# A change to a kernel

A Trainium2 kernel in raw Bass. Each change is traced through the code before it is run; then its result is given, and at the end why.

## The inputs

From the reference program:

~~~python
D_MODEL = 2048
BATCH = 1
SEQ = 256
DEPTH = 1
MIX_WIDTH = D_MODEL
DIFF_WIDTH = MIX_WIDTH // 2
MLA_WIDTH = MIX_WIDTH - DIFF_WIDTH
DH_DIFF = 64
DV_DIFF = 2 * DH_DIFF
H_DIFF = DIFF_WIDTH // DV_DIFF
QK_NOPE = 128
QK_ROPE = 64
QK_HEAD = QK_NOPE + QK_ROPE
V_MLA = 128
H_MLA = MLA_WIDTH // V_MLA
Q_LORA = 512
KV_LORA = 256
ROPE_THETA = 10000.0
D_FF = ((8 * D_MODEL + 3 * 256 - 1) // (3 * 256)) * 256
REL_BUCKETS = 32
REL_MAX_DIST = 128
Q_BLOCK = 128
EPS = 1e-6
Q_DIFF_COLS = H_DIFF * 2 * DH_DIFF
K_DIFF_COLS = H_DIFF * 2 * DH_DIFF
V_DIFF_COLS = H_DIFF * DV_DIFF
IN_COLS = Q_DIFF_COLS + K_DIFF_COLS + V_DIFF_COLS + Q_LORA + KV_LORA + QK_ROPE
MIX_WIDTH_2 = D_MODEL
GROUP_WIDTH = MIX_WIDTH_2 // 4
HEAD_DIM = 128
N_HEADS_PER_MIXER = GROUP_WIDTH // HEAD_DIM
CHUNK = 128
SHORT_CONV = 3
CONFORMER_CONV = 31
POOL_WINDOWS = (2, 4, 8, 16)
POOL_GROUP = GROUP_WIDTH // len(POOL_WINDOWS)
D_FF_2 = ((8 * D_MODEL // 3 + 255) // 256) * 256
PLE_DIM = 256
def setup_inputs(seed=0):
    out = dict(first_inputs(seed))
    for name, value in second_inputs(seed + 1).items():
        if name != "x":
            out[name + "_2"] = value
    return out
def setup_inputs(seed=0):
    import zlib
    import numpy as np
    out = dict(_drawn_inputs(seed))
    spreads = {}
    factors = {'g_norm1': 8.0,
     'g_q_diff': 8.0,
     'g_k_diff': 8.0,
     'lambda_vecs': 8.0,
     'g_subln': 24.021,
     'g_q_a': 8.0,
     'g_kv_a': 8.0,
     'g_q_mla': 8.0,
     'g_k_mla': 8.0,
     'g_norm2': 7.48,
     'sgu_ln_g_2': 49.6,
     'sgu_ln_b_2': 200.0,
     'sgu_b_2': 37.192,
     'cf_conv_b_2': 86.373,
     'cf_ln_g_2': 200.0,
     'cf_ln_b_2': 200.0,
     'norm_ple_g_2': 200.0,
     'norm_mix_g_2': 5.242,
     'pool_w_2': 3.689,
     'pool_scale_2': 8.0,
     'norm_ffn_g_2': 8.0,
     'p_2': 8.0,
     'w_ple_gate_2': 8.0,
     'w_ple_proj_2': 8.0}
    for name, (base, spread) in spreads.items():
        noise = np.random.default_rng([zlib.crc32(name.encode()), seed]).standard_normal(out[name].shape)
        drawn = base * np.exp(spread * noise) if base else spread * noise
        out[name] = __import__('jax').numpy.asarray(drawn.astype(out[name].dtype))
    for name, factor in factors.items():
        out[name] = (out[name] * factor).astype(out[name].dtype)
    return out
~~~

## The kernel

This version passes the check below. Parts that the changes do not touch are left out, as marked.

~~~python
import math
from contextlib import ExitStack
import concourse.bass as bass
import numpy as np
from concourse import mybir
F32 = mybir.dt.float32
F32R = mybir.dt.float32r
I32 = mybir.dt.int32
ALU = mybir.AluOpType
ACT = mybir.ActivationFunctionType
AX = mybir.AxisListType
P = 128
S = 256
TT = S // P
D = 2048
KT = D // P
NW = 512
PK = 2
UP = KT // PK
DFF = 5632
FFN_STEPS = DFF // NW
RAW, SPLIT, ADA = 6, 3, 4
HEADS = 8
DH = 64
NOPE, ROPE, QK = 128, 64, 192
VW = 128
# ... lines 27 to 32 stand in the diff
POOL_WINDOWS = (2, 4, 8, 16)
def rel_onehot():
# ... lines 35 to 59 left out
    first, n = {}, 0
    for name, size in sizes:
        first[name] = n
        n += size
    return first, n
FIRST, PIECES = stages()
IN1_ORDER = (6, 7)
IN2_ORDER = (5, 6, 0, 1, 2, 3, 4, 7)
def build(nc, io):
    with ExitStack() as ctx:
        def sem(name):
            return ctx.enter_context(nc.semaphore(name))
        base = 16512
        def at(name, kb, shape, dt=F32):
            return nc.alloc_sbuf_tensor_at(name, shape, dt, offset=base + int(kb * 1024))
# ... lines 75 to 81 left out
        gate = at("gate", 100, [P, D])
        ident = at("ident", 108, [P, P])
        ones = at("ones", 108.5, [P, P])
        col_a = at("col_a", 109, [P, P])
# ... lines 86 to 88 left out
        c_act = at("c_act", 110.5625, [P, KT])
# ... lines 90 to 92 left out
        gain2 = at("gain2", 110.8125, [P, KT])
        shift2 = at("shift2", 110.875, [P, KT])
# ... lines 95 to 102 left out
        rope_k = at("rope_k", 112, [P, TT, ROPE])
        gq_rope = at("gq_rope", 112.5, [P, ROPE])
# ... lines 105 to 110 stand in the diff
        cq_hi = at("cq_hi", 176.75, [P, 4, S], F32R)
        cq_lo = at("cq_lo", 180.75, [P, 4, S], F32R)
# ... lines 113 to 129 left out
        pe_t = at("pe_t", 193, [P, 2, 2, S])
        mixed = at("mixed", 197, [P, 2, TT, S])
# ... lines 132 to 143 stand in the diff
        z = at("z", 130, [P, TT, 4096])
        part = at("part", 16, [P, 2, 4, S])
# ... lines 146 to 161 left out
        final_g = at("final_g", 100, [P, D])
        result = at("result", 154, [P, TT, D])
        ps = ctx.enter_context(nc.psum_tensor("ps", [P, 8, NW], F32))
        rel_dram = nc.dram_tensor("rel_dram", (HEADS, P, 2 * S), F32, kind="Internal").ap()
# ... lines 166 to 172 stand in the diff
        small_landed, x_landed, consts_ready = sem("small_landed"), sem("x_landed"), sem("consts_ready")
        gate_landed = sem("gate_landed")
        step = sem("step")
        sumsq_act, rstd_ready, y_scaled = sem("sumsq_act"), sem("rstd_ready"), sem("y_scaled")
        c_ready, c_tanh_ready = sem("c_ready"), sem("c_tanh_ready")
        lam_ready, lam_exp = sem("lam_ready"), sem("lam_exp")
        rel_ready, rel_stored = sem("rel_ready"), sem("rel_stored")
        qkv_read, squares = sem("qkv_read"), sem("squares")
        lat_ready, qk_ready, mla_ready = sem("lat_ready"), sem("qk_ready"), sem("mla_ready")
        heads_turned, heads_copied, logits_done = sem("heads_turned"), sem("heads_copied"), sem("logits_done")
        maxes, exps_done, mix_ready = sem("maxes"), sem("exps_done"), sem("mix_ready")
        mix_turned, mix_copied, pv_done, pv_read = sem("mix_turned"), sem("mix_copied"), sem("pv_done"), sem("pv_read")
        bias_landed = [sem("bias_landed0"), sem("bias_landed1")]
        bias_used = sem("bias_used")
        tanh_done, hidden_ready, hidden_turned = sem("tanh_done"), sem("hidden_ready"), sem("hidden_turned")
        hid_hi_ready, hid_lo_ready = sem("hid_hi_ready"), sem("hid_lo_ready")
        out_landed = sem("out_landed")
        y_ready, sub_ready = sem("y_ready"), sem("sub_ready")
        pool_step, silu_step = sem("pool_step"), sem("silu_step")
        x_ready = sem("x_ready")
# ... lines 193 to 203 left out
        ada_view = io["w_ada"].rearrange("(k p) n -> p k n", p=P)
        def sp_block2(sp, piece):
# ... lines 206 to 222 left out
            def before_ffn2():
                sp.wait_ge(x_ready, 3)
                sp.dma_start(p_rows[:, :, :], io["p_2"].rearrange("b (t p) c -> p (b t) c", p=P)
                             if len(io["p_2"].shape) == 3 else io["p_2"].rearrange("(t p) c -> p t c", p=P)).then_inc(p_landed, 16)
                sp.dma_start(final_g[:, :], bass.AP(io["final_norm_g_2"].tensor, 0, [[0, P], [1, D]])).then_inc(final_landed, 16)
# ... lines 228 to 232 left out
            out = io["out"].rearrange("b (t p) d -> p (b t) d", p=P)
            for t in range(TT):
                sp.wait_ge(last_ready, t + 1)
                sp.dma_start(out[:, t, :], result[:, t, :]).then_inc(out_landed, 16)
# ... lines 237 to 242 stand in the diff
                elif m == RAW:
# ... lines 244 to 249 stand in the diff
                    slot = (f + 16 + m) % RAW
                    if m < 16:
                        piece(p, slot, (g_view, u_view)[m // UP], m % UP, bass.ds(i * NW + NW, NW))
# ... lines 253 to 258 stand in the diff
        def down(sp, p, slot, view, kt, n):
# ... lines 260 to 265 stand in the diff
                if not isinstance(p, int) or p >= RAW:
                    sp.wait_ge(pieces_used, p - RAW + 1)
                k0 = j * PK
                sp.dma_start(raw[:, slot, :, 0:width], view[:, k0:k0 + PK, cols]).then_inc(raw_landed[slot], 16)
# ... lines 270 to 297 stand in the diff
                    piece(p, p % RAW, w_view["w_q_b"], j, slice(u * NW, u * NW + NW))
                    p += 1
            for u in range(4):
                piece(p, p % RAW, w_view["w_kv_b"], 0, slice(u * NW, u * NW + NW))
                p += 1
            for m in range(RAW):
                piece(FIRST["out1"] + m, (FIRST["out1"] + m) % RAW, w_view["w_out"], m, slice(0, NW))
            sp.wait_ge(rel_stored, 16)
            for h in range(HEADS):
                if h >= 2:
                    sp.wait_ge(bias_used, h - 1)
# ... lines 309 to 317 stand in the diff
            for m in range(2 * UP, 4 * UP):
                p = FIRST["out1"] + m
                piece(p, p % RAW, w_view["w_out"], m % UP, slice(m // UP * NW, m // UP * NW + NW))
            sp_ffn(sp, piece, "ffn1", w_view["w_gate"], w_view["w_up"], w_view["w_down"])
            if STOP == 1:
                sp.wait_ge(x_ready, 2)
                sp.dma_start(io["out"].rearrange("b (t p) d -> p (b t) d", p=P), x[:, :, :]).then_inc(out_landed, 16)
                sp.wait_ge(out_landed, 16)
            else:
                sp_block2(sp, piece)
        def act_block2(env, operand_hi, sum_squares, scale_x):
            act, split, splits, split_body = env
            f = FIRST["in2"]
            act.wait_ge(x_ready, 2)
            sum_squares(3)
            scale_x(3)
            operand_hi(fm_hi, 8, AUX["in2"])
# ... lines 335 to 397 left out
        def _(act):
            counts = {"stage": 0}
            def split(p, slot, hi_slot, rounds, width=NW):
                act.wait_ge(raw_landed[slot], rounds)
                if not isinstance(p, int) or p >= SPLIT:
                    act.wait_ge(pieces_used, p - SPLIT + 1)
                act.activation(w_hi[:, hi_slot, :, 0:width], raw[:, slot, :, 0:width], ACT.Copy).then_inc(hi_ready, 1)
            def splits(a, b, width=NW):
                for p in range(a, min(b, 370 if STOP == 1 else PIECES)):
                    split(p, p % RAW, p % SPLIT, 16 * (p // RAW + 1), width)
            def split_body(i, a, body, which):
                for m in which:
                    p = a + m
                    split(i * body + p, p % RAW, p % SPLIT, i * (16 * (body // RAW)) + 16 * (p // RAW + 1))
            def operand_hi(dst, banks, first_bank):
                for k in range(banks):
                    b = counts["stage"]
                    act.wait_ge(aux_drained, first_bank + k + 1)
# ... lines 416 to 418 left out
            def sum_squares(n):
                act.activation(y[:, 0, :], x[:, 0, :], ACT.Square, accum_out=ssq[:, 0:1]).then_inc(sumsq_act, 1)
            def scale_x(n):
# ... lines 422 to 425 left out
            act_ffn_env = (act, split, splits, split_body)
# ... lines 427 to 489 left out
            def exps(n):
# ... lines 491 to 494 left out
                for c in range(comps):
                    for t in range(TT):
                        k = 2 * c + t
                        if n < HEADS:
                            src, scale = probs[:, n % 2, c, t, :], 1.0
                        else:
                            src, scale = ps[:, 2 * (n % 2), t * S:(t + 1) * S], QK ** -0.5
# ... lines 502 to 504 left out
            def copy_mix(n):
# ... lines 506 to 508 left out
                act.activation(mixed_t[:, n % 2, :, :].rearrange("p k t -> p (k t)"), ps[:, 6, :], ACT.Copy).then_inc(mix_copied, 1)
# ... lines 510 to 517 left out
            operand_hi(fm_hi, 8, AUX["mix1"])
            splits(74 + AHEAD, FIRST["ffn1"] + AHEAD)
            act.wait_ge(x_ready, 1)
            sum_squares(2)
            scale_x(2)
            operand_hi(fm_hi, 8, AUX["h2"])
            act_ffn(act_ffn_env, "ffn1", 0)
            if STOP != 1:
                act_block2(act_ffn_env, operand_hi, sum_squares, scale_x)
        def pool_block2(pool, rests, rest_loop, operand_lo):
            f = FIRST["in2"]
            pool.wait_ge(block2_landed, 5 * 16)
            pool.affine_select(out=sgu_rows[:, :, :], in_=sgu_rows[:, :, :], compare_op=ALU.is_ge, fill=0.0, base=0,
                               pattern=[[0, 4], [-1, P]], channel_multiplier=1).then_inc(sgu_masked, 1)
            operand_lo((fm_hi, fm_lo), 8)
            rests(f + AHEAD, f + 60 + AHEAD)
            for k, g in enumerate(MIX_ORDER):
                pool.wait_ge(part_hi, k + 1)
                pool.tensor_tensor(mix_lo[:, 4 * g:4 * g + 4, :], part[:, k % 2, :, :], mix_hi[:, 4 * g:4 * g + 4, :],
                                   ALU.subtract).then_inc(part_lo, 1)
                if k < 2:
                    rests(f + 60 + 2 * k + AHEAD, f + 62 + 2 * k + AHEAD)
            rests(f + 64 + AHEAD, FIRST["ffn2"] + AHEAD)
            operand_lo((fm_hi, fm_lo), 8)
            operand_lo((p_hi, p_lo), 1)
            pool_ffn(rests, rest_loop, "ffn2")
            rests(FIRST["ple_p"] + AHEAD, FIRST["ple_g"] + AHEAD)
            operand_lo((fm_hi, fm_lo), 8)
            rests(FIRST["ple_g"] + AHEAD, PIECES)
# ... lines 547 to 552 left out
        def _(pool):
            counts = {"stage": 0}
            def rest(p, slot, hi_slot, width=NW):
                pool.wait_ge(hi_ready, p + 1)
                pool.tensor_tensor(w_lo[:, slot, :, 0:width], raw[:, slot, :, 0:width], w_hi[:, hi_slot, :, 0:width],
                                   ALU.subtract).then_inc(lo_ready, 1)
            def rests(a, b, width=NW):
                for p in range(a, min(b, 370 if STOP == 1 else PIECES)):
                    rest(p, p % RAW, p % SPLIT, width)
            def rest_loop(a, n, body):
                with pool.Fori(0, n) as i:
                    for m in range(body):
                        p = a + m
                        rest(i * body + p, p % RAW, p % SPLIT)
            def operand_lo(dst, banks):
# ... lines 568 to 574 left out
            pool.memset(ident[:, :], 0.0).then_inc(pool_step, 1)
            pool.memset(ones[:, :], 1.0).then_inc(consts_ready, 1)
            pool.memset(unit_gain[:, :], 1.0).then_inc(consts_ready, 1)
            pool.wait_ge(pool_step, 1)
# ... lines 579 to 581 left out
            operand_lo((fm_hi, fm_lo), 8)
            rests(AHEAD, 8)
            rests(8, 16, 832 - NW)
            rests(16, 64 + AHEAD)
# ... lines 586 to 591 stand in the diff
            pool_ffn(rests, rest_loop, "ffn1")
            if STOP != 1:
                pool_block2(pool, rests, rest_loop, operand_lo)
        def dve_block2(env):
            dve, link, aux, rsqrt = env["dve"], env["link"], env["aux"], env["rsqrt"]
            mean_to_rstd, norm_x, operand, copy_unit = env["mean_to_rstd"], env["norm_x"], env["operand"], env["copy_unit"]
            f = FIRST["in2"]
            norm_x(3)
            operand(8, col_a[:, 112:128])
# ... lines 601 to 605 left out
            dve.tensor_copy(sgu_wt[:, :, :].rearrange("p h t -> p (h t)"), bank).then_inc(aux_drained, 1)
# ... lines 607 to 763 left out
        def dve_ffn(env, name, done, acc):
            dve, link = env["dve"], env["link"]
            f = FIRST[name]
            def silu(j, up_end, first):
                dve.wait_ge(tanh_done, j + 1)
                dve.scalar_tensor_tensor(silu_t[:, :, :], silu_t[:, :, :], 1.0, ps[:, 0:2, :], ALU.add, ALU.mult).then_inc(silu_step, 1)
# ... lines 770 to 773 left out
                dve.scalar_tensor_tensor(hidden[:, :, :], silu_t[:, :, :], 0.5, ps[:, 2:4, :], ALU.mult, ALU.mult).then_inc(hidden_ready, 1)
            def hidden_lo(n):
# ... lines 776 to 788 stand in the diff
                silu(i + done + 1, i * 24 + f + 32, False)
# ... lines 790 to 799 stand in the diff
                    for t in range(TT):
                        last = dve.tensor_tensor(y[:, t, cols], y[:, t, cols], gate[:, cols], ALU.mult)
# ... lines 802 to 805 left out
            dve.wait_ge(down_read, LEAD + 4 * (done + FFN_STEPS))
        @block.vector
        def _(dve):
            counts = {"step": 0, "aux": 0, "stage": 0}
            def link(ins):
                counts["step"] += 1
                ins.then_inc(step, 1)
                dve.wait_ge(step, counts["step"])
            def aux():
                b = counts["aux"]
                counts["aux"] += 1
                dve.wait_ge(aux_filled, b + 1)
                return ps[:, 4 + b % 4, :]
            def rsqrt(dst, src, tmp):
# ... lines 820 to 837 left out
            def operand(banks, gain, shift=None):
                for k in range(banks):
# ... lines 840 to 844 left out
                    for e in range(2):
                        kt = 2 * k + e
# ... lines 847 to 849 left out
                    last.then_inc(aux_drained, 1)
            def ada(n, slot, kt, landed, peeled=False):
                dve.wait_ge(ada_landed[slot], landed)
                c = c_act[:, kt:kt + 1] if isinstance(kt, int) else c_act[:, bass.ds(kt, 1)]
                if peeled:
                    dve.tensor_scalar(ada_acc[:, slot, :], ada_raw[:, slot, :], c, None, ALU.mult).then_inc(ada_used, 1)
                else:
                    dve.wait_ge(ada_used, n - 3)
                    dve.scalar_tensor_tensor(ada_acc[:, slot, :], ada_raw[:, slot, :], c, ada_acc[:, slot, :],
# ... lines 859 to 870 stand in the diff
            norm_x(1)
            bank = aux()
            dve.tensor_copy(col_a[:, :], bank[:, 0:P]).then_inc(c_ready, 1)
            dve.tensor_copy(col_b[:, :], bank[:, 128:203])
            link(dve.tensor_copy(col_c[:, :], bank[:, 256:256 + 4 * CONF_TAPS]))
            dve.sem_inc(aux_drained, 1)
# ... lines 877 to 879 left out
            dve.sem_inc(aux_drained, 1)
# ... lines 881 to 906 left out
            dve.tensor_tensor(shift1[:, :], bank[:, 0:KT], col_a[:, 32:48], ALU.add)
            link(dve.tensor_tensor(gain1[:, :], bank[:, KT:2 * KT], col_a[:, 48:64], ALU.add))
            dve.sem_inc(aux_drained, 1)
# ... lines 910 to 917 stand in the diff
                    copy_unit(1, 16, lambda t: lat[:, t, NW:832], 832 - NW)
# ... lines 919 to 927 left out
                last = dve.tensor_scalar(lat[:, t, NW:768], lat[:, t, NW:768], rstd[:, 2 + t:3 + t], None, ALU.mult)
# ... lines 929 to 936 stand in the diff
            dve.wait_ge(gate_landed, 16)
            for q in range(4):
# ... lines 939 to 946 stand in the diff
                                       AX.X, ALU.add))
            dve.sem_inc(qkv_read, 1)
            mean_to_rstd(64, DH)
# ... lines 950 to 1038 left out
            def read_pv(n):
                dve.wait_ge(pv_done, n + 1)
                src = ps[:, 7, 0:TT * VW].rearrange("p (t d) -> p t d", t=TT)
# ... lines 1042 to 1047 left out
            for s in range(2 * HEADS + 2):
                if s < 2 * HEADS:
                    logits(s)
                if 1 <= s <= 2 * HEADS:
                    combine(s - 1)
                if s >= 2:
# ... lines 1054 to 1060 stand in the diff
                        last = dve.tensor_tensor(sub_sq[:, t, :], y[:, t, 0:1024], y[:, t, 0:1024], ALU.mult)
                    link(last)
# ... lines 1063 to 1071 left out
            for u in range(4):
                dve.wait_ge(pieces_used, FIRST["out1"] + UP * (u + 1))
# ... lines 1074 to 1077 left out
                for t in range(TT):
                    last = dve.tensor_tensor(x[:, t, u * NW:(u + 1) * NW], x[:, t, u * NW:(u + 1) * NW], evac2[:, t, :], ALU.add)
# ... lines 1080 to 1095 stand in the diff
            if STOP != 1:
                dve_block2(env)
        def pe_block2(env, counts):
            pe, fill, turn_tiles, turn_y, product, unit = (env[k] for k in ("pe", "fill", "turn_tiles", "turn_y", "product", "unit"))
            f = FIRST["in2"]
            turn_y(3)
            pe.wait_ge(sgu_masked, 1)
            bank = fill()
            for h in range(4):
                last = pe.transpose(bank[:, h * P:(h + 1) * P], sgu_rows[:, h, :], ident[:, :])
            last.then_inc(aux_filled, 1)
# ... lines 1107 to 1142 left out
            for k in range(2):
# ... lines 1144 to 1149 left out
                last.then_inc(aux_filled, 1)
            pe.wait_ge(pooled_ready, 1)
            for k in range(2):
# ... lines 1153 to 1156 left out
                last.then_inc(aux_filled, 1)
            for u in range(4):
                unit(27 + u, mix_hi, mix_lo, KT, FIRST["out2"] + UP * u, mixers=True)
            turn_y(4)
            pe.wait_ge(p_landed, 16)
            turn_tiles(1, lambda kt, t: p_rows[:, t, kt * P:(kt + 1) * P])
            pe_ffn(env, "ffn2", FFN_STEPS, N_OUT2, counts["aux"], 35)
            for u in range(4):
                unit(N_OUT2 + u, p_hi, p_lo, 2, FIRST["ple_p"] + u, operand_after=43 if u == 0 else None)
            turn_y(5)
            for u in range(4):
                unit(N_OUT2 + 4 + u, fm_hi, fm_lo, KT, FIRST["ple_g"] + UP * u, operand_after=44 if u == 0 else None)
        def pe_ffn(env, name, done, units, aux_before, operand_after):
            pe, product = env["pe"], env["product"]
# ... lines 1171 to 1180 left out
            def turn_hidden(n):
                pe.wait_ge(hidden_ready, n)
                for k in range(4):
                    for t in range(TT):
# ... lines 1185 to 1194 stand in the diff
            with pe.Fori(0, FFN_STEPS - 1) as i:
# ... lines 1196 to 1204 stand in the diff
            def fill():
                b = counts["aux"]
                counts["aux"] += 1
                if b >= 4:
                    pe.wait_ge(aux_drained, b - 3)
                return ps[:, 4 + b % 4, :]
            def turn_tiles(banks, src):
                for k in range(banks):
# ... lines 1213 to 1216 left out
                    last.then_inc(aux_filled, 1)
            def turn_y(n):
                def src(kt, t):
# ... lines 1220 to 1224 left out
            def product(hi, lo, kts, p, banks, width=NW, like=None, operand_after=None, mixers=False):
                like = p if like is None else like
                for kt in range(kts):
                    piece = like + kt // PK
                    tile = MIX_TILES[kt] if mixers else kt
                    if mixers and kt % 4 == 0:
                        pe.wait_ge(part_lo, kt // 4 + 1)
                    if kt % PK == 0:
                        if operand_after is not None:
                            pe.wait_ge(stage_lo, operand_after + kt // 2 + 1)
                        pe.wait_ge(lo_ready, p + kt // PK + 1)
                    wh, wl = w_hi[:, piece % SPLIT, kt % PK, 0:width], w_lo[:, piece % RAW, kt % PK, 0:width]
                    for t in range(TT):
                        h, l = hi[:, tile, t * P:(t + 1) * P], lo[:, tile, t * P:(t + 1) * P]
                        for k, (a, b) in enumerate(((h, wh), (l, wh), (h, wl))):
                            last = pe.matmul(banks[t][:, 0:width], a, b, start=kt == 0 and k == 0, stop=kt == kts - 1 and k == 2)
                    if kt % PK == PK - 1:
                        last.then_inc(pieces_used, 1)
            def unit(r, hi, lo, kts, p, width=NW, operand_after=None, mixers=False):
# ... lines 1244 to 1246 left out
            def vector_columns(bank, col, group):
                acc = ada_acc[:, :, :].rearrange("p q n -> p (q n)")
                for j in range(KT):
                    k = group * D + j * P
                    last = pe.matmul(bank[:, col + j:col + j + 1], acc[:, k:k + P], ones[:, 0:1], start=True, stop=True)
                return last
            def vector_rows(group):
                for q in range(4):
                    bank = fill()
                    acc = ada_acc[:, :, :].rearrange("p q n -> p (q n)")
# ... lines 1257 to 1263 stand in the diff
            pe.transpose(bank[:, 0:P], rows_a[:, :], ident[:, :])
            pe.transpose(bank[:, 128:203], rows_b[0:75, :], ident[0:75, 0:75])
            pe.transpose(bank[:, 256:256 + 4 * CONF_TAPS], rows_c[0:4 * CONF_TAPS, :], ident[0:4 * CONF_TAPS, 0:4 * CONF_TAPS])\
              .then_inc(aux_filled, 1)
            bank = fill()
            pe.matmul(bank[0:HEADS, :], rel[:, :], onehot[:, :], start=True, stop=True).then_inc(aux_filled, 1)
            pe.wait_ge(ada_used, 64)
            bank = fill()
            vector_columns(bank, 0, 0)
            vector_columns(bank, KT, 1).then_inc(aux_filled, 1)
            turn_y(1)
            unit(0, fm_hi, fm_lo, KT, 0, operand_after=0)
            unit(1, fm_hi, fm_lo, KT, 8, 832 - NW)
            for r in range(2, 8):
                unit(r, fm_hi, fm_lo, KT, UP * r)
# ... lines 1279 to 1288 stand in the diff
                unit(11 + u, ckv_hi, ckv_lo, 2, FIRST["kv_b"] + u, operand_after=10 if u == 0 else None)
            def turn_heads(n):
                if n == 0:
                    pe.wait_ge(aux_drained, counts["aux"])
# ... lines 1293 to 1297 left out
                for a in range(2):
                    for t in range(TT):
                        if n < HEADS:
                            src = qkv[:, t, a * 1024 + n * P:a * 1024 + (n + 1) * P]
                        else:
                            src = (q_mla, kv_mla)[a][:, t, n - HEADS, 0:NOPE]
                        last = pe.transpose(ps[:, 4, a * S + t * P:a * S + (t + 1) * P], src, ident[:, :])
                if n >= HEADS and n % 2 == 0:
                    h = n - HEADS
                    for a in range(2):
                        for t in range(TT):
                            src = (q_pe, k_pe)[a][:, t, h:h + 2, :].rearrange("p h d -> p (h d)")
# ... lines 1310 to 1331 left out
            def turn_mix(n):
# ... lines 1333 to 1338 left out
                for k in range(2):
                    for t in range(TT):
                        src = mixed[:, n % 2, t, k * P:(k + 1) * P] if n < HEADS else probs[:, n % 2, 0, t, k * P:(k + 1) * P]
# ... lines 1342 to 1363 left out
            pe.wait_ge(pv_read, 2 * HEADS)
            pe.wait_ge(sub_ready, 1)
# ... lines 1366 to 1376 stand in the diff
STOP = 0
N_SMALL = 30
N_OUT1, N_OUT2 = 19, 31
# ... lines 1380 to 1386 stand in the diff
    import concourse.bacc as _bacc
    from concourse.bass_utils import run_bass_kernel_spmd as _run
    nc = _bacc.Bacc("TRN2", target_bir_lowering=False, num_devices=1)
    arrays, io = {}, {}
    for name, a in list(inputs.items()) + [(k, f()) for k, f in CONSTANTS.items()]:
# ... lines 1392 to 1395 left out
        io[name] = nc.dram_tensor(f"in_{name}", a.shape, F32, kind="ExternalInput").ap()
    io["out"] = nc.dram_tensor("out_0", (1, S, D), F32, kind="ExternalOutput").ap()
# ... lines 1398 to 1400 left out
~~~

## The check

Each version is built for the chip and then run in the instruction-level simulator with its race detector on. The run must end, and the outputs must be finite and agree with the reference within bounds. A version can fail by a data race, a semaphore race, a deadlock, NaN or inf, wrong values, a read of memory that it has not written, or a refusal by the build. The simulator fills memory that was never written with NaN and refuses most reads of bytes that still belong to an earlier tile. The race detector takes semaphore waits and drains, with what follows from them, as order. Queue order serves between TensorE's matmuls and transposes, except in the row-tile case below; on another engine it does not order a compute instruction's write after an earlier compute instruction's read, whatever the distance. It also counts as data races, when nothing orders them, two engines on one PSUM bank and 32-partition quadrant, reads included; two matmuls from different row tiles of one tiling mode into one bank and quadrant; and two Pool instructions in which different Q7 cores both read or both write the same 16 partitions, the cores being counted from each operand's start partition. A wait on an engine's compute instruction covers its earlier compute instructions. Most reads of SBUF or PSUM bytes last written under another tensor's name are refused, padding included.

## Change 1, to the kernel above

~~~diff
--- before.py
+++ after.py
@@ -27,6 +27,11 @@
 LAMBDA_INIT = 0.8 - 0.6 * math.exp(-0.3 * 0)
 EPS = 1e-6
 REL_BUCKETS, REL_MAX_DIST = 32, 128
+ADA1, ADA2, ADA3 = 64, 96, 160
+ADA_POOL = (1, 2, 3)
+ADA_LANDED2, ADA_LANDED3 = 16 * (ADA2 // ADA), 16 * (ADA3 // ADA)
+ADA_DVE = ADA2 + (ADA - len(ADA_POOL)) * KT
+WIDE_FIRST = KT - (FFN_STEPS - 1)
 AHEAD = SPLIT
 GELU_C = math.sqrt(2.0 / math.pi)
 CONF_TAPS, SHORT_TAPS = 31, 3
@@ -105,6 +110,7 @@
         gk_rope = at("gk_rope", 112.75, [P, ROPE])
         cs = at("cs", 113, [P, TT, ROPE])
         ada_raw = at("ada_raw", 114, [P, ADA, 1024])
+        ada_wide = at("ada_wide", 114, [P, 2, D])
         ada_acc = at("ada_acc", 130, [P, 4, 1024])
         qkv = at("qkv", 146, [P, TT, 3072])
         lat = at("lat", 170, [P, TT, 832])
@@ -132,12 +138,12 @@
         bias = at("bias", 201, [P, 2, TT, S])
         turn = at("turn", 184.75, [P, 4, TT, ROPE // 2 * 2])
         rope_t = at("rope_t", 197, [P, 2, TT * HEADS * ROPE // 2])
-        sub_sq = at("sub_sq", 114, [P, TT, HEADS * VW])
+        sub_sq = at("sub_sq", 146, [P, TT, HEADS * VW])
         stage = at("stage", 189, [P, 4, PK * S])
-        silu_t = at("silu_t", 114, [P, TT, NW])
-        hidden = at("hidden", 118, [P, TT, NW])
-        hid_hi = at("hid_hi", 122, [P, 4, S], F32R)
-        hid_lo = at("hid_lo", 126, [P, 4, S], F32R)
+        silu_t = at("silu_t", 146, [P, TT, NW])
+        hidden = at("hidden", 150, [P, TT, NW])
+        hid_hi = at("hid_hi", 154, [P, 4, S], F32R)
+        hid_lo = at("hid_lo", 158, [P, 4, S], F32R)
         evac2 = at("evac2", 197, [P, TT, NW])
         mix_hi = at("mix_hi", 114, [P, KT, S], F32R)
         mix_lo = at("mix_lo", 162, [P, KT, S], F32R)
@@ -166,7 +172,7 @@
         raw_landed = [sem(f"raw_landed{i}") for i in range(RAW)]
         hi_ready, lo_ready, pieces_used = sem("hi_ready"), sem("lo_ready"), sem("pieces_used")
         ada_landed = [sem(f"ada_landed{i}") for i in range(ADA)]
-        ada_used = sem("ada_used")
+        ada_used, ada_pool_used, gate2_filled = sem("ada_used"), sem("ada_pool_used"), sem("gate2_filled")
         unit_read, down_read = sem("unit_read"), sem("down_read")
         aux_filled, aux_drained = sem("aux_filled"), sem("aux_drained")
         stage_hi, stage_lo = sem("stage_hi"), sem("stage_lo")
@@ -237,6 +243,11 @@
             sp.wait_ge(out_landed, TT * 16)
         def sp_ffn(sp, piece, name, g_view, u_view, d_view, between=None):
             f = FIRST[name]
+            def wide(n, slot, kt, landed_before=None):
+                sp.wait_ge(ada_used, n)
+                src = wide_view[:, kt, 5 * D:6 * D] if isinstance(kt, int) else \
+                    wide_view[:, bass.ds(kt, 1), 5 * D:6 * D].rearrange("p o n -> p (o n)")
+                sp.dma_start(ada_wide[:, slot, :], src).then_inc(ada_landed[slot], 16)
             for m in range(2 * UP):
                 if m == RAW and between:
                     between()
@@ -244,6 +255,11 @@
                     sp.wait_ge(unit_read, N_OUT1)
                     sp.dma_start(gate[:, :], bass.AP(io["b_ada"].tensor, 5 * D, [[0, P], [1, D]])).then_inc(gate_landed, 16)
                 piece(f + m, (f + m) % RAW, (g_view, u_view)[m // UP], m % UP, slice(0, NW))
+                if not between and 1 <= m // 2 <= WIDE_FIRST and m % 2 == 0:
+                    k = m // 2 - 1
+                    if k == 0:
+                        sp.wait_ge(ada_pool_used, KT * len(ADA_POOL))
+                    wide(ADA_DVE + max(k - 1, 0), k % 2, k)
             with sp.Fori(0, FFN_STEPS - 1) as i:
                 for m in range(24):
                     p = i * 24 + f + 16 + m
@@ -253,6 +269,8 @@
                     else:
                         d = m - 16
                         down(sp, p, slot, d_view, i * 4 + d % 2 * PK, d // 2)
+                    if m == 12 and not between:
+                        wide(i + ADA_DVE + WIDE_FIRST, 0, i + WIDE_FIRST)
             for d in range(8):
                 p = f + 16 + 24 * (FFN_STEPS - 1) + d
                 down(sp, p, p % RAW, d_view, (FFN_STEPS - 1) * 4 + d % 2 * PK, d // 2)
@@ -260,6 +278,10 @@
             sp.wait_ge(pieces_used, p - RAW + 1)
             k = slice(kt, kt + PK) if isinstance(kt, int) else bass.ds(kt, PK)
             sp.dma_start(raw[:, slot, :, :], view[:, k, n * NW:(n + 1) * NW]).then_inc(raw_landed[slot], 16)
+        def ada_count(kt, q, on_pool):
+            mine = [k for k in range(ADA) if (k in ADA_POOL) == on_pool]
+            return (0 if on_pool else ADA2) + kt * len(mine) + mine.index(q) + 1
+        wide_view = ada_view
         @block.sync
         def _(sp):
             def piece(p, slot, view, j, cols, width=NW):
@@ -270,28 +292,33 @@
             def ada(n, slot, kt, first):
                 if not isinstance(n, int) or n >= ADA:
                     sp.wait_ge(ada_used, n - ADA + 1)
-                cols = slice(first + slot * 1024, first + slot * 1024 + 1024)
+                ada_load(slot, kt, first)
+            def ada_load(slot, kt, first):
+                cols = slice(first, first + 1024)
                 src = ada_view[:, kt, cols] if isinstance(kt, int) else ada_view[:, bass.ds(kt, 1), cols].rearrange("p o n -> p (o n)")
                 sp.dma_start(ada_raw[:, slot, :], src).then_inc(ada_landed[slot], 16)
             sp.dma_start(x[:, :, :], io["x"].rearrange("b (t p) d -> p (b t) d", p=P)).then_inc(x_landed, 16)
             sp.dma_start(gate[:, :], bass.AP(io["b_ada"].tensor, 2 * D, [[0, P], [1, D]])).then_inc(gate_landed, 16)
             for q in range(4):
-                ada(q, q, 0, 0)
+                ada(q, q, 0, q * 1024)
             with sp.Fori(1, KT) as kt:
                 for q in range(4):
-                    ada(kt * 4 + q, q, kt, 0)
+                    ada(kt * 4 + q, q, kt, q * 1024)
+            def gate1(m):
+                if m % 2 == 0:
+                    m //= 2
+                    ada(ADA1 + m, m % ADA, m // 2, 2 * D + m % 2 * 1024)
             v = w_view["w_in"]
             for n, u in enumerate(IN1_ORDER):
                 width = NW if u == 6 else 832 - NW
                 for j in range(UP):
                     piece(n * UP + j, (n * UP + j) % RAW, v, j, slice(u * NW, u * NW + width), width)
-                    m = n * UP + j
-                    ada(64 + m, m % ADA, m // ADA, 2 * D)
+                    gate1(n * UP + j)
             for u in range(6):
                 for j in range(UP):
                     m = (u + 2) * UP + j
                     piece(m, m % RAW, v, j, slice(u * NW, (u + 1) * NW))
-                    ada(64 + m, m % ADA, m // ADA, 2 * D)
+                    gate1(m)
             p = FIRST["q_b"]
             for u in range(3):
                 for j in range(2):
@@ -309,9 +336,15 @@
                 for t in range(TT):
                     src = bass.AP(rel_dram.tensor, h * P * 2 * S + S - 1 - t * P, [[2 * S - 1, P], [1, S]])
                     sp.dma_start(bias[:, h % 2, t, :], src).then_inc(bias_landed[h % 2], 16)
-                for m in range(8):
-                    n = 8 * h + m
-                    ada(128 + n, n % ADA, n // ADA, 4 * D)
+                for m in range(8 * h, 8 * h + 8):
+                    q, kt = m % ADA, m // ADA
+                    if kt == 0:
+                        sp.wait_ge(ada_used, ADA2 - ADA + 1 + q)
+                    elif q in ADA_POOL:
+                        sp.wait_ge(ada_pool_used, ada_count(kt - 1, q, True))
+                    else:
+                        sp.wait_ge(ada_used, ada_count(kt - 1, q, False))
+                    ada_load(q, kt, 3 * D + q * 1024)
             for m in range(RAW, 2 * UP):
                 p = FIRST["out1"] + m
                 piece(p, p % RAW, w_view["w_out"], m % UP, slice(m // UP * NW, m // UP * NW + NW))
@@ -586,6 +619,16 @@
             operand_lo((cq_hi, cq_lo), 2)
             operand_lo((ckv_hi, ckv_lo), 1)
             rests(64 + AHEAD, 74 + AHEAD)
+            for kt in range(KT):
+                for q in ADA_POOL:
+                    pool.wait_ge(ada_landed[q], ADA_LANDED2 + 16 * (kt + 1))
+                    if kt == 0:
+                        pool.wait_ge(aux_drained, AUX["mix1"])
+                        pool.tensor_scalar(ada_acc[:, q, :], ada_raw[:, q, :], c_act[:, 0:1], None, ALU.mult).then_inc(ada_pool_used, 1)
+                    else:
+                        pool.wait_ge(ada_pool_used, ada_count(kt - 1, q, True))
+                        pool.scalar_tensor_tensor(ada_acc[:, q, :], ada_raw[:, q, :], c_act[:, kt:kt + 1], ada_acc[:, q, :],
+                                                  ALU.mult, ALU.add).then_inc(ada_pool_used, 1)
             operand_lo((fm_hi, fm_lo), 8)
             rests(74 + AHEAD, FIRST["ffn1"] + AHEAD)
             operand_lo((fm_hi, fm_lo), 8)
@@ -776,13 +819,16 @@
                 dve.wait_ge(hid_hi_ready, n)
                 dve.tensor_tensor(hid_lo[:, :, :].rearrange("p k t -> p (k t)"), ps[:, 2:4, :].rearrange("p b t -> p (b t)"),
                                   hid_hi[:, :, :].rearrange("p k t -> p (k t)"), ALU.subtract).then_inc(hid_lo_ready, 1)
-            def add_down(m, d, end):
+            def add_down(m, d, end, bank=4):
                 dve.wait_ge(pieces_used, end)
                 dve.wait_ge(down_read, LEAD + m - 3)
                 for t in range(TT):
-                    last = dve.tensor_tensor(acc[:, t, d * NW:(d + 1) * NW], ps[:, 4 + 2 * (d % 2) + t, :],
+                    last = dve.tensor_tensor(acc[:, t, d * NW:(d + 1) * NW], ps[:, bank + 2 * (d % 2) + t, :],
                                              acc[:, t, d * NW:(d + 1) * NW], ALU.add)
                 last.then_inc(down_read, 1)
+            if acc is y:
+                for k in range(WIDE_FIRST):
+                    env["gate2"](ADA_DVE + k, k % 2, k, (ADA_LANDED3) + 16 * (k // 2 + 1))
             silu(done, f + 16, done == 0)
             hidden_lo(done + 1)
             with dve.Fori(0, FFN_STEPS - 1) as i:
@@ -790,10 +836,19 @@
                 for d in range(4):
                     add_down(i * 4 + 4 * done + d, d, i * 24 + f + 34 + 2 * d)
                 hidden_lo(i + done + 2)
+                if acc is y:
+                    env["gate2"](i + ADA_DVE + WIDE_FIRST, 0, i + WIDE_FIRST, i * 16 + ADA_LANDED3 + 16 * ((WIDE_FIRST + 1) // 2 + 1))
             f += 16 + 24 * (FFN_STEPS - 1)
+            if acc is y:
+                dve.wait_ge(gate_landed, 32)
+                for q in range(4):
+                    bank = env["aux"]()
+                    dve.tensor_tensor(gate[:, q * NW:(q + 1) * NW], bank, gate[:, q * NW:(q + 1) * NW], ALU.add)\
+                       .then_inc(aux_drained, 1)
+                dve.wait_ge(aux_drained, env["counts"]["aux"])
             for d in range(4):
                 m = 4 * (done + FFN_STEPS - 1) + d
-                add_down(m, d, f + 2 * d + 2)
+                add_down(m, d, f + 2 * d + 2, 0)
                 if acc is y:
                     dve.wait_ge(down_read, LEAD + m + 1)
                     cols = slice(d * NW, (d + 1) * NW)
@@ -859,12 +914,42 @@
                                              ALU.mult, ALU.add).then_inc(ada_used, 1)
             def ada_n(n):
                 ada(n, n % ADA, n // ADA % KT, 16 * (n // ADA + 1), n // ADA % KT == 0)
+            def gate1(m):
+                n = ADA1 + m
+                dve.wait_ge(ada_landed[m % ADA], 16 * (n // ADA + 1))
+                q, kt = m % 2, m // 2
+                if kt == 0:
+                    dve.tensor_scalar(ada_acc[:, q, :], ada_raw[:, m % ADA, :], c_act[:, 0:1], None, ALU.mult).then_inc(ada_used, 1)
+                else:
+                    dve.wait_ge(ada_used, n - 1)
+                    dve.scalar_tensor_tensor(ada_acc[:, q, :], ada_raw[:, m % ADA, :], c_act[:, kt:kt + 1], ada_acc[:, q, :],
+                                             ALU.mult, ALU.add).then_inc(ada_used, 1)
+            def shift_scale2(m):
+                q, kt = m % ADA, m // ADA
+                if q in ADA_POOL:
+                    return
+                dve.wait_ge(ada_landed[q], ADA_LANDED2 + 16 * (kt + 1))
+                if kt == 0:
+                    dve.tensor_scalar(ada_acc[:, q, :], ada_raw[:, q, :], c_act[:, 0:1], None, ALU.mult).then_inc(ada_used, 1)
+                else:
+                    dve.wait_ge(ada_used, ada_count(kt - 1, q, False))
+                    dve.scalar_tensor_tensor(ada_acc[:, q, :], ada_raw[:, q, :], c_act[:, kt:kt + 1], ada_acc[:, q, :],
+                                             ALU.mult, ALU.add).then_inc(ada_used, 1)
+            def gate2(n, slot, kt, landed):
+                acc = ada_acc[:, 0:2, :].rearrange("p q n -> p (q n)")
+                dve.wait_ge(ada_landed[slot], landed)
+                if isinstance(kt, int) and kt == 0:
+                    dve.tensor_scalar(acc, ada_wide[:, slot, :], c_act[:, 0:1], None, ALU.mult).then_inc(ada_used, 1)
+                else:
+                    c = c_act[:, kt:kt + 1] if isinstance(kt, int) else c_act[:, bass.ds(kt, 1)]
+                    dve.wait_ge(ada_used, n)
+                    dve.scalar_tensor_tensor(acc, ada_wide[:, slot, :], c, acc, ALU.mult, ALU.add).then_inc(ada_used, 1)
             def copy_unit(r, end, dst, width=NW):
                 dve.wait_ge(pieces_used, end)
                 for t in range(TT):
                     last = dve.tensor_copy(dst(t), ps[:, 2 * (r % 2) + t, 0:width])
                 last.then_inc(unit_read, 1)
-            env = dict(dve=dve, link=link, aux=aux, rsqrt=rsqrt, mean_to_rstd=mean_to_rstd, norm_x=norm_x,
+            env = dict(dve=dve, link=link, aux=aux, gate2=gate2, rsqrt=rsqrt, mean_to_rstd=mean_to_rstd, norm_x=norm_x,
                        operand=operand, copy_unit=copy_unit, counts=counts)
             dve.sem_inc(down_read, LEAD)
             dve.wait_ge(x_landed, 16)
@@ -910,8 +995,8 @@
             link(dve.scalar_tensor_tensor(gain1[:, :], gain1[:, :], 1.0, col_a[:, 16:32], ALU.add, ALU.mult))
             operand(8, gain1, shift1)
             for r in range(2):
-                for m in range(8):
-                    ada_n(64 + 8 * r + m)
+                for m in range(4):
+                    gate1(4 * r + m)
                 if r == 0:
                     copy_unit(0, 8, lambda t: lat[:, t, 0:NW])
                 else:
@@ -929,8 +1014,8 @@
             last.then_inc(lat_ready, 1)
             dve.wait_ge(rel_stored, 16)
             for r in range(2, 8):
-                for m in range(8):
-                    ada_n(64 + 8 * r + m)
+                for m in range(4):
+                    gate1(4 * r + m)
                 copy_unit(r, UP * (r + 1), lambda t: qkv[:, t, (r - 2) * NW:(r - 1) * NW])
             operand(2, col_b[:, 64:68])
             operand(1, col_b[:, 68:70])
@@ -939,8 +1024,6 @@
                 bank = aux()
                 dve.tensor_tensor(gate[:, q * NW:(q + 1) * NW], bank, gate[:, q * NW:(q + 1) * NW], ALU.add)\
                    .then_inc(aux_drained, 1)
-            bank = aux()
-            dve.tensor_tensor(shift2[:, :], bank[:, 0:KT], col_a[:, 80:96], ALU.add).then_inc(aux_drained, 1)
             for t in range(TT):
                 dve.wait_ge(squares, t + 1)
                 link(dve.tensor_reduce(ssq[:, t * 32:(t + 1) * 32], y[:, t, :].rearrange("p (g d) -> p g d", d=DH),
@@ -1054,7 +1137,7 @@
                     read_pv(s - 2)
                 if s < HEADS:
                     for m in range(8):
-                        ada_n(128 + 8 * s + m)
+                        shift_scale2(8 * s + m)
                 if s == 12:
                     dve.wait_ge(pv_read, HEADS)
                     for t in range(TT):
@@ -1080,16 +1163,12 @@
                 link(last)
             dve.sem_inc(x_ready, 1)
             bank = aux()
-            link(dve.tensor_tensor(gain2[:, :], bank[:, 0:KT], col_a[:, 96:112], ALU.add))
+            dve.tensor_tensor(shift2[:, :], bank[:, 0:KT], col_a[:, 80:96], ALU.add)
+            link(dve.tensor_tensor(gain2[:, :], bank[:, KT:2 * KT], col_a[:, 96:112], ALU.add))
             dve.sem_inc(aux_drained, 1)
             link(dve.scalar_tensor_tensor(gain2[:, :], gain2[:, :], 1.0, col_a[:, 64:80], ALU.add, ALU.mult))
             norm_x(2)
             operand(8, gain2, shift2)
-            dve.wait_ge(gate_landed, 32)
-            for q in range(4):
-                bank = aux()
-                dve.tensor_tensor(gate[:, q * NW:(q + 1) * NW], bank, gate[:, q * NW:(q + 1) * NW], ALU.add)\
-                   .then_inc(aux_drained, 1)
             link(dve.memset(y[:, :, :], 0.0))
             dve_ffn(env, "ffn1", 0, y)
             dve.sem_inc(x_ready, 1)
@@ -1185,10 +1264,12 @@
                         last = pe.transpose(ps[:, 2 + k // 2, k % 2 * S + t * P:k % 2 * S + (t + 1) * P],
                                             hidden[:, t, k * P:(k + 1) * P], ident[:, :])
                 last.then_inc(hidden_turned, 1)
-            def down(m, p, like):
+            def down(m, p, like, bank=4):
                 for d in range(4):
-                    pe.wait_ge(down_read, LEAD + m + d - 1)
-                    product(hid_hi, hid_lo, 4, p + 2 * d, (ps[:, 4 + 2 * (d % 2), :], ps[:, 5 + 2 * (d % 2), :]), NW, like + 2 * d)
+                    if bank or d >= 2:
+                        pe.wait_ge(down_read, LEAD + m + d - 1)
+                    b = bank + 2 * (d % 2)
+                    product(hid_hi, hid_lo, 4, p + 2 * d, (ps[:, b, :], ps[:, b + 1, :]), NW, like + 2 * d)
             gate_up(done, f, f, True)
             turn_hidden(done + 1)
             pe.wait_ge(aux_drained, aux_before)
@@ -1196,9 +1277,13 @@
                 gate_up(i + done + 1, i * 24 + f + 16, f + 16, False)
                 down(i * 4 + 4 * done, i * 24 + f + 32, f + 32)
                 turn_hidden(i + done + 2)
+            pe.wait_ge(down_read, LEAD + 4 * (done + FFN_STEPS - 1))
+            if not done:
+                pe.wait_ge(ada_used, ADA_DVE + KT)
+                env["vector_rows"](0)
             pe.wait_ge(hid_lo_ready, done + FFN_STEPS)
             p = f + 16 + 24 * (FFN_STEPS - 1)
-            down(4 * (done + FFN_STEPS - 1), p, p)
+            down(4 * (done + FFN_STEPS - 1), p, p, 0)
         @block.tensor
         def _(pe):
             counts = {"aux": 0}
@@ -1257,7 +1342,7 @@
                     k = group * D + q * NW
                     last = pe.matmul(bank, ones[:, :], acc[:, k:k + NW], start=True, stop=True)
                     last.then_inc(aux_filled, 1)
-            pe_env = dict(pe=pe, fill=fill, turn_tiles=turn_tiles, turn_y=turn_y, product=product, unit=unit)
+            pe_env = dict(pe=pe, vector_rows=vector_rows, fill=fill, turn_tiles=turn_tiles, turn_y=turn_y, product=product, unit=unit)
             pe.wait_ge(consts_ready, 3)
             pe.wait_ge(small_landed, N_SMALL * 16)
             bank = fill()
@@ -1279,10 +1364,8 @@
             pe.wait_ge(lat_ready, 1)
             turn_tiles(2, lambda kt, t: lat[:, t, kt * P:(kt + 1) * P])
             turn_tiles(1, lambda kt, t: lat[:, t, NW + kt * P:NW + (kt + 1) * P])
-            pe.wait_ge(ada_used, 128)
+            pe.wait_ge(ada_used, ADA2)
             vector_rows(0)
-            bank = fill()
-            vector_columns(bank, 0, 1).then_inc(aux_filled, 1)
             for u in range(3):
                 unit(8 + u, cq_hi, cq_lo, 4, FIRST["q_b"] + 2 * u, operand_after=8 if u == 0 else None)
             for u in range(4):
@@ -1366,11 +1449,12 @@
             turn_tiles(8, lambda kt, t: y[:, t, kt * P:(kt + 1) * P])
             for u in range(4):
                 unit(15 + u, fm_hi, fm_lo, KT, FIRST["out1"] + UP * u, operand_after=11 if u == 0 else None)
-            pe.wait_ge(ada_used, 192)
+            pe.wait_ge(ada_used, ADA_DVE)
+            pe.wait_ge(ada_pool_used, KT * len(ADA_POOL))
             bank = fill()
-            vector_columns(bank, 0, 0).then_inc(aux_filled, 1)
+            vector_columns(bank, 0, 0)
+            vector_columns(bank, KT, 1).then_inc(aux_filled, 1)
             turn_y(2)
-            vector_rows(1)
             pe_ffn(pe_env, "ffn1", 0, N_OUT1, counts["aux"], 19)
             if STOP != 1:
                 pe_block2(pe_env, counts)
@@ -1380,7 +1464,7 @@
 MIX_ORDER = (2, 1, 0, 3)
 MIX_TILES = [4 * g + k for g in MIX_ORDER for k in range(4)]
 LEAD = 4
-AUX = {"h1": 3, "cq": 11, "ckv": 13, "mix1": 19, "h2": 28, "in2": 40, "ffn2": 65, "p": 73, "ple": 74}
+AUX = {"h1": 3, "cq": 11, "ckv": 13, "mix1": 18, "h2": 27, "in2": 39, "ffn2": 64, "p": 72, "ple": 73}
 CONSTANTS = {"rel_onehot": rel_onehot, "rope": rope_tables, "pool_m": pool_matrices}
 def kernel(**inputs):
     import numpy as _np
~~~

### Trace

1. Hunks in order.
- Constants: ADA2=96, ADA3=160, ADA_LANDED2=384, ADA_LANDED3=640, ADA_DVE=96+16=112, WIDE_FIRST=16-10=6.
- SBUF: `ada_wide` aliases `ada_raw` (114 to 130). `sub_sq`, `silu_t`, `hidden`, `hid_hi`, `hid_lo` move to 146 to 162.
- Semaphores `ada_pool_used` and `gate2_filled` are added.
- SP: wide loads inside ffn1; ADA loads are re-counted.
- Pool: 48 ADA accumulations.
- DVE: `add_down` gains a bank; `gate1`, `shift_scale2`, `gate2` are new; the gate drain moves to the end of ffn1.
- PE: the last `down` uses banks 0 to 3 in both FFNs; `vector_rows(1)` before ffn1 gives way to `vector_rows(0)` inside it.
- AUX entries drop by one from mix1 on.

2. Do the landing counts match? Phase one puts 16 loads in each slot, gate1 8 more: 24*16=384=ADA_LANDED2. Shift and scale add 16 each: 640=ADA_LANDED3. Wide k=0..5 alternates, so slot 0 holds three; loop trip i=0 waits 640+16*(7//2+1)=704, the fourth. Trip 9 waits 704+144=848, the thirteenth (kt 15). The counts agree.

3. Are the load waits strong enough for reuse? At kt=0, slot q waits `ada_used` 93+q, which is the last gate1 user of that slot. For kt=5, q=0 the wait is 96+4+0+1=101, DVE's consumption of kt 4. For q=2 the Pool count is 4*3+1+1=14, also the right one. Wide k=0 waits 112 and Pool 48, so all of `ada_raw` is consumed. k=2 waits 113, freeing slot 0; k=5 waits 116, after k=3. Loop i=0 waits 118 and i=9 waits 127. Each follows the reader of its slot.

4. Pool writes `ada_acc` q=1..3 at kt=0 while PE read q=0,1 for gate1. `pool.wait_ge(aux_drained, AUX["mix1"])` is 18: 3+8+2+1 banks then four gate banks. DVE drains those after PE's `vector_rows(0)`, so that read is over. Later trips wait on the previous write of the same q through `ada_count(kt-1, q, True)`. Operands are all in SBUF; the Trainium skill does not name `scalar_tensor_tensor` among GpSimd's operations, nor exclude it.

5. Can Pool or SP stall here? Pool needs loads up to h=7, which SP issues after `bias_used` 6. The head loop uses DVE, ACT and PE, and the `rests` before it already covered pieces to 76. The Pool work that follows is the mix1 operand, which needs the head loop finished anyway. No cycle shows.

6. ffn1 wide loop: DVE runs six `gate2` before `silu`. SP reaches m=12 after `pieces_used >= f+7`, which PE's first `gate_up` supplies without `silu`. In trip i, SP waits 118+i, the `gate2` at the end of DVE's trip i-1. PE's trip i-1 has all its pieces loaded already, through f+24i+15. No circular wait.

7. Gate end: PE waits `down_read >= LEAD+40`, so banks 4 to 7 are read out, and `ada_used >= 128`, all sixteen `gate2`. Fill indices 35 to 38 give in2=39, as AUX says. DVE waits `gate_landed` 32 and then `aux_drained` 39 before multiplying by `gate`. `gate2` kt=0 overwrites `ada_acc` only after `aux()` for gain2, which follows both `vector_columns`. This part holds.

8. SBUF move: `sub_sq` at 146 overlays `qkv`; it is written at s=12 after `pv_read >= HEADS`, when the diff heads' V reads are done. `silu_t` starts in ffn1 after that. In ffn2 the same bytes held `z`. The block-two names of lines 146 to 161 are left out and cannot be checked against 146 to 162.

9. Last `down`, bank 0. Banks 0,1 were read by `silu` before `hidden_ready`, which `turn_hidden` waits for. Banks 2,3 were read by ACT and DVE before `hid_lo_ready`, also waited for. So d=0 and d=1 need no `down_read`. With m=40 in ffn1, d=2 waits LEAD+41 and d=3 waits LEAD+42, the reads of d=0 and d=1. Inside the four products the banks are safe.

10. Who uses banks 0 to 3 after them? In ffn1 the next PE work is `turn_y(3)`, on banks 4 to 7; it needs the `y` that DVE scales after all adds, and later units follow. In ffn2, `done` is 11, no `vector_rows` runs, and `pe_ffn` ends at `down(..., p, 0)`. Next comes `unit(N_OUT2 + u, p_hi, p_lo, 2, ...)` with r=31. `copy_unit` reads `ps[:, 2 * (r % 2) + t, ...]`, so unit 31 fills banks 2 and 3.

11. Ffn2's d=3 product is in banks 0+2*(3%2)=2 and 3. DVE's `add_down` starts reading it once `pieces_used` reaches f+8, the increment of that product's last matmul. Does PE wait for this read before unit 31? `operand_after=43` asks `stage_lo >= 44`, and Pool's `operand_lo((p_hi, p_lo), 1)` runs before `pool_ffn`, so it is met. `lo_ready` for ple_p follows ACT's split, which waits `pieces_used` and the raw load, both fed by PE and SP progress. None of these printed waits covers DVE's `down_read` for d=3.

12. Could `unit` close it? Its lines 1244 to 1246 are left out. Unit numbering points to `unit_read`, and N_OUT2=31 counts only earlier units, already read before ffn2. Before the change, the last `down` used banks 4 to 7, and banks 2,3 were protected by `hid_lo_ready`; that older protection says nothing about a read of d=3. `dve.wait_ge(down_read, LEAD + 4 * (done + FFN_STEPS))` is on DVE and does not hold PE. Unit 32 meets d=2 in banks 0,1 similarly, unless its own wait on earlier units reaches past it.

13. Consequence: PE's `start=True` matmuls write banks 2,3 with nothing printed ordering them after DVE's reads. The skill's PSUM page says hardware does not arbitrate a TensorE write against a VectorE access in one bank and quadrant; it is a collision. The detector counts it even when values survive.

14. Weighing: the ADA counts, Pool sharing and the gate move close. The unordered reuse of banks 2,3 after ffn2 is the fault met, on any schedule the detector examines, unless the left-out lines of `unit` wait on `down_read`. The forecast is a data race.

Verdict before the run: it fails with a data race (chance of passing: 13 in 100).

### Result

The version was refused by the build.

~~~text
ValueError: I-3110: Engine Pool is invalid for TensorScalarPtr instruction. Must be DVE. A scalar_tensor_tensor runs only on the Vector engine (DVE), and the compiler refuses the program. Use nc.vector.scalar_tensor_tensor
  line 1482, in kernel: build(nc, io)
  line 585, in build: @block.gpsimd
  line 630, in _: pool.scalar_tensor_tensor(ada_acc[:, q, :], ada_raw[:, q, :], c_act[:, kt:kt + 1], ada_acc[:, q, :],
~~~

## Trying a fix

The build refuses the `pool.scalar_tensor_tensor` at line 630: the error allows this instruction only on DVE. The change put it on Pool for kt 1 to 15 and q 1 to 3, 45 calls. The three `pool.tensor_scalar` calls of kt=0 were built before it without complaint. The repair must form scale and add from forms Pool takes, keep one `ada_pool_used` increment per load, and order the scaled values before the add. Scaling `ada_raw` in place needs no space and keeps the sharing; moving the work to DVE would undo it. The unused `gate2_filled` becomes the new step's semaphore. The build stopped before any run, so steps 10 to 13 remain untested: DVE's last ffn2 read of banks 2 and 3 has no printed order before unit 31. A `down_read` wait closes that.

~~~diff
--- before.py
+++ after.py
@@ -173,5 +173,5 @@
         hi_ready, lo_ready, pieces_used = sem("hi_ready"), sem("lo_ready"), sem("pieces_used")
         ada_landed = [sem(f"ada_landed{i}") for i in range(ADA)]
-        ada_used, ada_pool_used, gate2_filled = sem("ada_used"), sem("ada_pool_used"), sem("gate2_filled")
+        ada_used, ada_pool_used, ada_scaled = sem("ada_used"), sem("ada_pool_used"), sem("ada_scaled")
         unit_read, down_read = sem("unit_read"), sem("down_read")
         aux_filled, aux_drained = sem("aux_filled"), sem("aux_drained")
@@ -628,6 +628,8 @@
                     else:
                         pool.wait_ge(ada_pool_used, ada_count(kt - 1, q, True))
-                        pool.scalar_tensor_tensor(ada_acc[:, q, :], ada_raw[:, q, :], c_act[:, kt:kt + 1], ada_acc[:, q, :],
-                                                  ALU.mult, ALU.add).then_inc(ada_pool_used, 1)
+                        pool.tensor_scalar(ada_raw[:, q, :], ada_raw[:, q, :], c_act[:, kt:kt + 1], None, ALU.mult).then_inc(ada_scaled, 1)
+                        pool.wait_ge(ada_scaled, ada_count(kt - 1, q, True))
+                        pool.tensor_tensor(ada_acc[:, q, :], ada_raw[:, q, :], ada_acc[:, q, :],
+                                           ALU.add).then_inc(ada_pool_used, 1)
             operand_lo((fm_hi, fm_lo), 8)
             rests(74 + AHEAD, FIRST["ffn1"] + AHEAD)
@@ -1285,4 +1287,5 @@
             p = f + 16 + 24 * (FFN_STEPS - 1)
             down(4 * (done + FFN_STEPS - 1), p, p, 0)
+            pe.wait_ge(down_read, LEAD + 4 * (done + FFN_STEPS))
         @block.tensor
         def _(pe):
~~~

Both Pool forms are already in the kernel. `ada_scaled` reaches 1 to 45 in step with `ada_count(kt - 1, q, True)`, and SP refills a slot only after the add. `ada_pool_used` still ends at 48. DVE reaches `LEAD + 4 * (done + FFN_STEPS)` from products PE has already issued, so the new wait should not deadlock. The main risk is the left-out block-two placements beside the buffers moved to 146 to 162. A pass is more likely than not. Chance of passing: 69 in 100.

The patched version passed the check.

The run confirms that the build accepts the split pair and that the patched version passes the check; it was not run on a chip. The patch cures the refusal and keeps ADA work on Pool. The `down_read` wait was not tested alone, so the race it guards against is not proven. In ffn1 that wait is likely more order than needed, because `turn_y(3)` already follows DVE's adds. The placements left out of block two were a guess that the pass bears out.

## Why change 1 failed

The rule comes from the message: Pool has no `scalar_tensor_tensor`, so the fused form belongs on the Vector engine. Before the change every accumulation into `ada_acc` ran on `dve`, which kept these lines legal. Semaphore values and bytes play no part in the refusal, and it does not reach `tensor_scalar` with a pointer scalar, which the patched version uses on Pool in both branches.

On a chip. The build refuses this version, so no program exists and nothing reaches a chip.

The trace in hindsight. Step 4 went wrong. It reached `pool.scalar_tensor_tensor`, took the page as neither naming nor excluding it, and moved on, assuming legality from silence. The printed kernel gave a hint, though no proof: its printed Pool arithmetic is `pool.tensor_tensor`, while every printed `scalar_tensor_tensor` is on `dve`. In the printed lines the change brings the fused form to Pool for the first time.

The race of steps 9 to 13 was not run, because the build stopped first. Step 14 and the verdict forecast that race as the fault met and counted the Pool work as sound, and both were wrong about this result. Unit 31 does reuse banks 2 and 3, which the last `down` now fills. In ffn2 the patched version's `pe.wait_ge(down_read, LEAD + 4 * (done + FFN_STEPS))` waits for 4+88, which covers the d=3 read. The race is likely real, unless a left-out line of `unit` waits for that read, but no run shows it.

Step 6's number is right for the wide loads before the loop. Inside the loop, at m=12 of trip 0, the piece is f+28, so its wait is f+23, and it needs PE inside trip 0, after `silu`. The conclusion holds, because the six earlier `gate2` calls need nothing from the loop.

To carry over. When a change moves arithmetic from the Vector engine to Pool, check each instruction by name for that engine before any semaphores. `scalar_tensor_tensor` is refused on Pool, whereas the patched version builds with `tensor_scalar` followed by `tensor_tensor` there.
